# A change to a kernel

A Trainium2 kernel in raw Bass. Each change is traced through the code before it is run; then its result is given, and at the end why.

## The inputs

From the reference program:

~~~python
D_MODEL = 1024
BATCH = 1
SEQ = 1024
DEPTH = 2
DEC_BATCH = 8
DEC_SEQ = 8
PAST_LEN = 2048
PAGE_SIZE = 128
F32 = jnp.float32
N_EVEN = (DEPTH + 1) // 2
N_ODD = DEPTH // 2
GLA_HEADS = 4
GLA_DK = 64
GLA_DV = 128
GLA_GATE_RANK = 16
GLA_TAU = 16.0
GLA_CHUNK = 16
DSA_HEADS = 8
DSA_KV_HEADS = 2
DSA_GROUP = DSA_HEADS // DSA_KV_HEADS
HEAD_DIM = 64
IDX_HEADS = 8
IDX_DIM = 64
DSA_TOPK = 256
DSA_QBLOCK = 128
SWA_HEADS = 16
SWA_KV_HEADS = 4
SWA_GROUP = SWA_HEADS // SWA_KV_HEADS
WINDOW = 128
ROPE_THETA = 150000.0
D_FF = -(-8 * D_MODEL // (3 * 256)) * 256
ALPHA = (2.0 * DEPTH) ** 0.25
BETA = (8.0 * DEPTH) ** -0.25
LN_EPS = 1e-5
RMS_EPS = 1e-6
EVEN_COLS = (GLA_HEADS * GLA_DK, GLA_HEADS * GLA_DK, GLA_HEADS * GLA_DV, GLA_HEADS * GLA_DV, GLA_GATE_RANK,
             DSA_HEADS * HEAD_DIM, DSA_KV_HEADS * HEAD_DIM, DSA_KV_HEADS * HEAD_DIM,
             IDX_HEADS * IDX_DIM, IDX_DIM, IDX_HEADS)
EVEN_MIX = GLA_HEADS * GLA_DV + DSA_HEADS * HEAD_DIM
def setup_inputs(seed: int = 0) -> dict:
    key = jax.random.key(seed)
    ks = iter(jax.random.split(key, 32))
    nrm = lambda shape, scale: jax.random.normal(next(ks), shape, F32) * scale
    n_pages = PAST_LEN // PAGE_SIZE
    n_used = DEC_BATCH * n_pages
    n_pool = n_used + (n_used + 3) // 4
    perm = jax.random.permutation(next(ks), n_pool)
    page_table = perm[:n_used].reshape(DEC_BATCH, n_pages).astype(jnp.int32)
    return {
        "x_prompt": nrm((BATCH, SEQ, D_MODEL), 1.0),
        "x_sample": nrm((DEC_BATCH, DEC_SEQ, D_MODEL), 1.0),
        "cache_k": nrm((N_EVEN, n_pool, PAGE_SIZE, DSA_KV_HEADS, HEAD_DIM), 1.0),
        "cache_v": nrm((N_EVEN, n_pool, PAGE_SIZE, DSA_KV_HEADS, HEAD_DIM), 1.0),
        "cache_idx": nrm((N_EVEN, n_pool, PAGE_SIZE, IDX_DIM), 1.0),
        "state_gla": nrm((N_EVEN, DEC_BATCH, GLA_HEADS, GLA_DK, GLA_DV), 1.0),
        "state_swa_k": nrm((N_ODD, DEC_BATCH, WINDOW, SWA_KV_HEADS, HEAD_DIM), 1.0),
        "state_swa_v": nrm((N_ODD, DEC_BATCH, WINDOW, SWA_KV_HEADS, HEAD_DIM), 1.0),
        "page_table": page_table,
        "w_in_even": nrm((N_EVEN, D_MODEL, sum(EVEN_COLS)), D_MODEL ** -0.5),
        "gla_gate_w2": nrm((N_EVEN, GLA_GATE_RANK, GLA_HEADS * GLA_DK), GLA_GATE_RANK ** -0.5),
        "gla_gate_b": nrm((N_EVEN, GLA_HEADS * GLA_DK), 0.1),
        "gla_norm_g": 1.0 + nrm((N_EVEN, GLA_DV), 0.02),
        "w_out_even": nrm((N_EVEN, EVEN_MIX, D_MODEL), EVEN_MIX ** -0.5 * BETA),
        "w_in_odd": nrm((N_ODD, D_MODEL, sum(ODD_COLS)), D_MODEL ** -0.5),
        "swa_sinks": nrm((N_ODD, SWA_HEADS), 1.0),
        "w_out_odd": nrm((N_ODD, ODD_MIX, D_MODEL), ODD_MIX ** -0.5 * BETA),
        "ffn_w_gu": nrm((DEPTH, D_MODEL, 2 * D_FF), D_MODEL ** -0.5),
        "ffn_w_down": nrm((DEPTH, D_FF, D_MODEL), D_FF ** -0.5 * BETA),
        "ln_g": 1.0 + nrm((DEPTH, 2, D_MODEL), 0.02),
        "ln_b": nrm((DEPTH, 2, D_MODEL), 0.02),
    }
def setup_inputs(seed=0):
    import zlib
    import numpy as np
    out = dict(_drawn_inputs(seed))
    spreads = {}
    factors = {'gla_norm_g': 31.054,
     'swa_sinks': 8.0,
     'cache_k': 4.07,
     'cache_v': 3.288,
     'cache_idx': 3.466}
    for name, (base, spread) in spreads.items():
        noise = np.random.default_rng([zlib.crc32(name.encode()), seed]).standard_normal(out[name].shape)
        drawn = base * np.exp(spread * noise) if base else spread * noise
        out[name] = __import__('jax').numpy.asarray(drawn.astype(out[name].dtype))
    for name, factor in factors.items():
        out[name] = (out[name] * factor).astype(out[name].dtype)
    return out
~~~

## The kernel

This version passes the check below. Parts that the changes do not touch are left out, as marked.

~~~python
from contextlib import ExitStack
import math
import concourse.bass as bass
from concourse import mybir
ALU = mybir.AluOpType
ACT = mybir.ActivationFunctionType
AX_X = mybir.AxisListType.X
F32 = mybir.dt.float32
F32R = mybir.dt.float32r
BF16 = mybir.dt.bfloat16
I32 = mybir.dt.int32
U8 = mybir.dt.uint8
P = 128
D = 1024
KD = D // P
# ... lines 16 to 18 left out
NTOK = SEQ + NS
# ... lines 20 to 28 left out
D_FF = 2816
KF = D_FF // P
# ... lines 31 to 45 left out
def load_pages(eng, pages, n_pool, b, j0, j1, places, group=4):
# ... lines 47 to 53 left out
def bcast_rows(ap1d, n, parts=P):
# ... lines 55 to 88 left out
    w_v = A["w_in_even"][0].rearrange("(k p) n -> p k n", p=P)
# ... lines 90 to 108 left out
        sb = lambda n, s, d=F32: ctx.enter_context(nc.sbuf_tensor(f"ine_{n}", s, d))
        sem = lambda n: st.sem(f"ine_{n}")
        raws = [sb("w", [P, KD, NP])]
        w_hi, w_lo = sb("w_hi", [P, RING, NP], F32R), sb("w_lo", [P, RING, NP], F32R)
        x_hi, x_lo = sb("x_hi", [P, KD, NTOK], F32R), sb("x_lo", [P, KD, NTOK], F32R)
# ... lines 114 to 116 left out
        ps = ctx.enter_context(nc.psum_tensor("ine_ps", [P, 8, 512], F32))
        w_in, w_split_hi, w_split, block_done = [sem("w_in0"), sem("w_in1")], sem("w_split_hi"), sem("w_split"), sem("block_done")
# ... lines 119 to 161 left out
        def split_hi(act, c, k):
            g = KD * c + k
            if k == 0:
                act.wait_ge(w_in[side(c)], landed[c])
            if g >= RING:
                wait_block(act, g - RING)
            nc.scalar.copy(w_hi[:, g % RING, 0:width[c]], raw_of(c)[:, k, 0:width[c]]).then_inc(w_split_hi, 1)
        def split_lo(eng, subtract, c, k):
            g, n = KD * c + k, width[c]
            eng.wait_ge(w_split_hi, g + 1)
            subtract(w_lo[:, g % RING, 0:n], raw_of(c)[:, k, 0:n], w_hi[:, g % RING, 0:n].bitcast(F32), ALU.subtract).then_inc(w_split, 1)
# ... lines 173 to 300 left out
            def _(pool):
                pool.wait_ge(pin, 16)
                load_index(pool, 0, 0, PAGES, 1)
                pool.wait_ge(t_done, 2 * TILES)
                load_index(pool, 2, 0, PAGES, 1)
                wait_staged(pool)
                load_index(pool, 4, 0, PAGES, 1)
                pool.wait_ge(it_done, NQ)
                load_index(pool, 6, 0, PAGES, 1)
                pool.wait_ge(lst_done, 1)
                for f in range(2):
                    pool.dma_start(oth[NS * f:NS * f + NS, :], lst[NS * (1 - f):NS * (1 - f) + NS, :]).then_inc(oth_in, 16)
# ... lines 313 to 382 left out
            def x_part(t, j):
                i, h = j // 2, j % 2
                return t[:, 4 * h:4 * h + 4, i * P:i * P + rows(i)]
# ... lines 386 to 490 left out
        A_sb = gsb("A", [P, 2, 2, P])
# ... lines 492 to 505 left out
        silu_done, gate_done = gsem("silu_done"), gsem("gate_done")
# ... lines 507 to 911 left out
def dsa_out(nc, st, A, C, O, YTs, hT, bias_ahead):
# ... lines 913 to 916 left out
    T_GR, T_DQ, T_END = 0, 512, 1024
# ... lines 918 to 925 left out
        first, again = all_dots(S0 + 1, range(2)), all_dots(S0 + 1, range(2, 4))
# ... lines 927 to 975 left out
    with ExitStack() as ctx:
        sb = lambda n, s, d=F32: ctx.enter_context(nc.sbuf_tensor(f"dsa_{n}", s, d))
        sem = lambda n: st.sem(f"dsa_{n}")
# ... lines 979 to 986 left out
        IQ = sb("IQ", [P, RING_Q, 512])
        identb = sb("identb", [P, P], BF16)
        causal = sb("causal", [P, P])
        Pb, PT = sb("P", [P, 2, SEQ]), sb("PT", [P, 2, NT, P])
        mx, nm, sm, rs = sb("mx", [P, 2]), sb("nm", [P, 2]), sb("sm", [P, 2, NH]), sb("rs", [P, NH])
        wbuf, gb = sb("wo", [P, 2, KD, 512]), sb("gb", [P, 2, D])
        X, YT = sb("X", [P, RING_X, D]), sb("YT", [P, 2, KD, P])
        stats, mv, rstd = sb("stats", [P, NO, 12]), sb("mv", [P, NO, 2]), sb("rstd", [P, NO, 1])
        ps = ctx.enter_context(nc.psum_tensor("dsa_ps", [P, 8, 512], F32))
        gain_in = sem("gain_in")
        cin, w_in, x_in, saved = (sem("const_in"), [sem("w_in0"), sem("w_in1")], [sem(f"x_in{k}") for k in range(RING_X)],
                                  sem("x_saved"))
# ... lines 999 to 1022 left out
        with nc.Block() as block:
# ... lines 1024 to 1233 left out
            def _(act):
                def first_copy(u):
                    act.wait_ge(p7_done, pass_no[u] + 1)
                    b7, full = first_bank(u), first_bank(u).rearrange("p (a t) -> p a t", a=4)
# ... lines 1238 to 1244 left out
                def query_copy(name):
                    kind, s = name
                    act.wait_ge(t_done, number[name] + 1)
                    to = iqT[:, :, :] if kind == "iq" else qT[:, s % 2, :, :]
# ... lines 1249 to 1309 left out
                for n, (i, m) in enumerate(UNITS):
                    mine = unit_dots.get((i, m), [])
# ... lines 1312 to 1375 left out
            def _(dve):
# ... lines 1377 to 1405 left out
                def top_round(s, k):
                    t = BLOCK[s]
                    L = (t + 1) * P
                    if k == 0:
                        dve.wait_ge(dots_added, dot_no[("dots", t, 7, chunks(t) - 1)] + 1)
                        link(nc.vector.tensor_tensor(sc[:, L - P:L], sc[:, L - P:L], causal[:, :], ALU.add))
                    src = sc if k == 0 else wk
                    link(nc.vector.max(m8[:, :], src[:, 0:L]))
                    link(nc.vector.match_replace(wk[:, 0:L], m8[:, :], src[:, 0:L], TAKEN))
                    if k == 0:
                        dve.sem_inc(search_begun, 1)
                    if k == TOPK // 8 - 1:
                        nc.vector.tensor_scalar(bias[:, s % RING_B, 0:L], wk[:, 0:L], -2e38, NEG, ALU.is_ge, ALU.mult).then_inc(b_done, 1)
# ... lines 1419 to 1428 left out
                def scaled_outputs(i):
                    T = tile(i)
# ... lines 1431 to 1433 left out
                    for kv in range(2):
                        ins = nc.vector.tensor_tensor(
                            T[:, T_DQ + kv * 256:T_DQ + (kv + 1) * 256].rearrange("p (g d) -> p g d", g=4),
                            ps[:, 6, kv * 256:(kv + 1) * 256].rearrange("p (g d) -> p g d", g=4),
                            rs[:, kv::2].unsqueeze(2).to_broadcast([P, 4, HD]), ALU.mult)
                    ins.then_inc(y_done, 1)
                for h in range(2):
                    row_max(0, h)
# ... lines 1442 to 1451 stand in the diff
                    for s, k in mine[early:]:
                        top_round(s, k)
                    if m == 2:
# ... lines 1455 to 1468 left out
def dsa_sample(nc, st, A, C, O, Hs, XT, bias_ahead):
# ... lines 1470 to 1475 left out
    with ExitStack() as ctx:
        sb = lambda n, s, d=F32: ctx.enter_context(nc.sbuf_tensor(f"smp_{n}", s, d))
        sem = lambda n: st.sem(f"smp_{n}")
        pages = sb("pages", [1, NB * PAGES], I32)
        KI, IQ = sb("KI", [P, NT, W_KI]), sb("IQ", [P, AHEAD, 512])
# ... lines 1481 to 1489 left out
        Pb, PT = sb("P", [P, LK]), sb("PT", [P, PAGES + 1, P])
# ... lines 1491 to 1493 left out
        ps = ctx.enter_context(nc.psum_tensor("smp_ps", [P, 8, 512], F32))
# ... lines 1495 to 1516 left out
        def load(eng, b):
            if b >= 4:
                eng.wait_ge(kt_done, 4 * (b - 3))
            key_of = lambda j: Kp[:, b % 4, j, :].rearrange("p o c -> p (o c)")
            value_of = lambda j: Vp[:, b, j, :].rearrange("p o c -> p (o c)")
            load_pages(eng, pages, n_pool, b, 0, PAGES, [(A["cache_k"][0], key_of, k_in[b % 4]), (A["cache_v"][0], value_of, v_in[b])])
        with nc.Block() as block:
# ... lines 1524 to 1541 left out
            def _(pool):
                pool.wait_ge(pin, 16)
                for b in (1, 3, 5, 7):
                    load(pool, b)
                for p in range(NP_):
                    pool.wait_ge(y_done, p + 1)
                    for b2 in range(2):
                        pool.dma_start(bass.AP(scr_y.tensor, (2 * p + b2) * DEC_SEQ * 512, [[HD, 8], [512, DEC_SEQ], [1, HD]]),
                                       yq[64 * b2:64 * b2 + 64, p, :]).then_inc(y_out, 16)
                pool.wait_ge(y_out, 32 * NP_)
                pool.dma_start(Hs[0:NS, C_DQ:C_DQ + 512], scr_y).then_inc(y_in, 16)
                pool.wait_ge(y_in, 16)
# ... lines 1554 to 1694 left out
            def _(dve):
# ... lines 1696 to 1725 left out
                first = len([u for u in dots if u[0] == 0])
# ... lines 1727 to 1753 left out
class LayerNorm:
# ... lines 1755 to 1758 left out
        sb = lambda n, s: ctx.enter_context(nc.sbuf_tensor(f"{tag}_{n}", s, F32))
# ... lines 1760 to 1763 left out
    def load(self, eng):
        for k in range(2):
            eng.dma_start(self.gb[:, k, :], self.src[k]).then_inc(self.gb_in, 16)
    def dve_half_stats(self, i, h, link):
        link(self.nc.vector.bn_stats(self.stats[0:rows(i), i, 6 * h:6 * h + 6], self.X[0:rows(i), i, 512 * h:512 * h + 512]))
    def dve_center(self, dve, i, link):
        r, v, x = rows(i), self.nc.vector, self.X[0:rows(i), i, :]
        link(v.bn_aggr(self.mv[0:r, i, :], self.stats[0:r, i, :]))
        v.tensor_scalar(self.mv[0:r, i, 1:2], self.mv[0:r, i, 1:2], LN_EPS, None, ALU.add).then_inc(self.var_ready, 1)
        if i == 0:
            dve.wait_ge(self.gb_in, 32)
        v.scalar_tensor_tensor(out=x, in0=x, scalar=self.mv[0:r, i, 0:1], in1=self.gb[0:r, 0, :],
                               op0=ALU.subtract, op1=ALU.mult).then_inc(self.gained, 1)
# ... lines 1777 to 1787 left out
        dve.wait_ge(self.std_ready, i + 1)
        self.nc.vector.reciprocal(self.rstd[0:r, i, :], self.rstd[0:r, i, :]).then_inc(self.rstd_ready, 1)
    def pool(self, pool, i):
# ... lines 1791 to 1901 stand in the diff
    w_v = A["ffn_w_down"][l].rearrange("(k p) n -> p k n", p=P)
    order = [(c, k) for c in range(LAST - 1) for k in range(KF)]
    for k in range(KF):
        order += [(LAST - 1, k)] + ([(LAST, k - 1)] if k >= 1 else [])
    order.append((LAST, KF - 1))
    at = {ck: n for n, ck in enumerate(order)}
    groups = [(k0, min(k0 + AG, KF)) for k0 in range(0, KF, AG)]
    NG = len(groups)
    with ExitStack() as ctx:
        sb = lambda n, s, d=F32: ctx.enter_context(nc.sbuf_tensor(f"{tag}_{n}", s, d))
        sem = lambda n: st.sem(f"{tag}_{n}")
        X, raw = sb("X", [P, TILES, D]), sb("w", [P, RAW, NF])
        w_hi, w_lo = sb("w_hi", [P, KF, NF], F32R), sb("w_lo", [P, KF, NF], F32R)
        a_hi, a_lo = sb("a_hi", [P, 2, NTOK], F32R), sb("a_lo", [P, 2, NTOK], F32R)
        ps = ctx.enter_context(nc.psum_tensor(f"{tag}_ps", [P, 8, 512], F32))
        ln = LayerNorm(st, ctx, f"{tag}_ln", l, 1, X, A)
        w_in = [sem(f"w_in{q}") for q in range(RAW)]
        w_hi_done, w_split, a_hi_done, a_split = sem("w_hi_done"), sem("w_split"), sem("a_hi_done"), sem("a_split")
# ... lines 1920 to 1925 stand in the diff
            return ps[0:rows(i), (5, 0, 1)[i % 3], 0:NF]
        def wait_block(eng, c, k):
            if k == KF - 1:
                eng.wait_ge(bank_done, NB * (c + 1))
            else:
                eng.wait_ge(block_done, (KF - 1) * c + k + 1)
        def wait_a_slot(eng, n):
            if n >= KF * LAST + 2:
                eng.wait_ge(unit_done, n - 2 - KF * LAST + 1)
            elif n >= 2:
                wait_block(eng, (n - 2) // KF, (n - 2) % KF)
# ... lines 1937 to 1939 left out
        with nc.Block() as block:
            @block.sync
            def _(sp):
                for n, (c, k) in enumerate(order):
                    if n >= RAW:
                        sp.wait_ge(w_split, n - RAW + 1)
                    sp.dma_start(raw[:, n % RAW, :], w_v[:, k, NF * c:NF * c + NF]).then_inc(w_in[n % RAW], 16)
                    if n == RAW:
                        ln.load(sp)
                for i in range(TILES):
                    sp.wait_ge(ln.norm_done, i + 1)
                    sp.dma_start(y_out(i), X[0:rows(i), i, :]).then_inc(stored, 16)
                sp.wait_ge(stored, 16 * TILES)
# ... lines 1953 to 2002 left out
            def _(act):
                def w_part(c, k):
                    n = at[(c, k)]
                    act.wait_ge(w_in[n % RAW], 16 * (n // RAW + 1))
                    if c >= 1:
                        wait_block(act, c - 1, k)
                    nc.scalar.copy(w_hi[:, k, :], raw[:, n % RAW, :]).then_inc(w_hi_done, 1)
                def tile_split(i, g):
# ... lines 2011 to 2013 left out
                    nc.scalar.copy(tile_part(a_hi, n % 2, i, g), aT[:, k0:k1, i * P:i * P + rows(i)]).then_inc(a_hi_done, 1)
# ... lines 2015 to 2019 left out
                                       ps[:, 6 + j % 2, :].rearrange("p (k t) -> p k t", k=4)[:, :, 0:r]).then_inc(t_copied, 1)
                for c in range(LAST):
                    for k in range(KF):
# ... lines 2023 to 2028 stand in the diff
                for i in range(TILES):
                    for g in range(NG):
                        tile_split(i, g)
                        if i == 0 and g == 1:
                            w_part(LAST, KF - 1)
# ... lines 2034 to 2037 left out
                    if XT is not None and i >= 3:
# ... lines 2039 to 2042 left out
                if XT is not None:
                    for i in range(TILES - 3, TILES):
# ... lines 2045 to 2050 stand in the diff
                    ln.pool(pool, i)
            @block.vector
            def _(dve):
                link = chained(dve, dch)
                def add(c, i, src):
                    xs = X[0:rows(i), i, NF * c:NF * c + NF]
                    nc.vector.scalar_tensor_tensor(out=xs, in0=xs, scalar=ALPHA, in1=src, op0=ALU.mult,
                                                   op1=ALU.add).then_inc(added, 1)
                def w_part(c, k):
                    n = at[(c, k)]
                    dve.wait_ge(w_hi_done, n + 1)
                    nc.vector.tensor_tensor(w_lo[:, k, :], raw[:, n % RAW, :], w_hi[:, k, :].bitcast(F32),
                                            ALU.subtract).then_inc(w_split, 1)
                def tile_split(i, g):
# ... lines 2065 to 2067 left out
                    nc.vector.tensor_tensor(tile_part(a_lo, n % 2, i, g), aT[:, k0:k1, i * P:i * P + rows(i)],
                                            tile_part(a_hi, n % 2, i, g).bitcast(F32), ALU.subtract).then_inc(a_split, 1)
# ... lines 2070 to 2114 left out
def odd_in_projection(nc, st, C, w, XT, H):
# ... lines 2116 to 2120 left out
    w_v = w.rearrange("(k p) n -> p k n", p=P)
    with ExitStack() as ctx:
        sb = lambda n, s, d=F32, **kw: ctx.enter_context(nc.sbuf_tensor(f"{tag}_{n}", s, d, **kw))
        sem = lambda n: st.sem(f"{tag}_{n}")
        raw = sb("w", [P, KD, NP])
        w_hi, w_lo = sb("w_hi", [P, RING, NP], F32R), sb("w_lo", [P, RING, NP], F32R)
        x_hi, x_lo = sb("x_hi", [P, KD, NTOK], F32R), sb("x_lo", [P, KD, NTOK], F32R)
        cs, sn = sb("cos", [P, TILES, 32]), sb("sin", [P, TILES, 32])
        xc, xs = sb("xc", [P, TILES, 4, 2, 32]), sb("xs", [P, 2, 4, 2, 32])
        ps = ctx.enter_context(nc.psum_tensor(f"{tag}_ps", [P, 8, 512], F32))
        w_in, w_split_hi, w_split, block_done = sem("w_in"), sem("w_split_hi"), sem("w_split"), sem("block_done")
# ... lines 2132 to 2145 left out
            def _(sp):
                for c in range(NCH):
                    if c >= 1:
                        sp.wait_ge(w_split, KD * c)
                    for a, b, n in chunks[c]:
                        sp.dma_start(raw[:, :, a:a + n], w_v[:, :, b:b + n]).then_inc(w_in, 16)
                    if c == 0:
                        sp.dma_start(cs[:, :, :], C["cos"]).then_inc(cin, 16)
                        sp.dma_start(sn[:, :, :], C["sin"]).then_inc(cin, 16)
# ... lines 2155 to 2185 left out
            def _(act):
                for c in range(NCH):
                    for k in range(KD):
                        if c == 0:
                            nc.scalar.copy(x_hi[:, k, :], XT[:, k, :]).then_inc(x_split_hi, 1)
                        g = KD * c + k
                        if k == 0:
                            act.wait_ge(w_in, landed[c])
                        if g >= RING:
                            wait_block(act, g - RING)
                        nc.scalar.copy(w_hi[:, g % RING, :], raw[:, k, :]).then_inc(w_split_hi, 1)
                        if k == RING - 1 and c >= 1:
                            copy_out(act, nc.scalar.copy, 0, act_evac, c - 1)
                copy_out(act, nc.scalar.copy, 0, act_evac, NCH - 1)
# ... lines 2200 to 2246 left out
def swa_out(nc, st, A, C, O, H, YTs, hT):
# ... lines 2248 to 2271 left out
    with ExitStack() as ctx:
        sb = lambda n, s, d=F32: ctx.enter_context(nc.sbuf_tensor(f"odd_{n}", s, d))
        sem = lambda n: st.sem(f"odd_{n}")
        wbuf, gb = sb("w", [P, 2, KD, 512]), sb("gb", [P, 2, D])
        X = sb("X", [P, 4, D])
# ... lines 2277 to 2281 left out
        Pb, PT, YT = sb("P", [P, 2, 4, 2 * P]), sb("PT", [P, 2, 8, P]), sb("YT", [P, 2, KD, P])
        ps = ctx.enter_context(nc.psum_tensor("odd_ps", [P, 8, 512], F32))
        gain_in = sem("gain_in")
        cin, w_in, x_in, saved, stored = (sem("const_in"), [sem("w_in0"), sem("w_in1")], [sem(f"x_in{k}") for k in range(4)],
                                          sem("x_saved"), sem("stored"))
# ... lines 2287 to 2289 left out
        o_done, y_done, mm_done, added = sem("o"), sem("y"), sem("mm_done"), sem("added")
# ... lines 2291 to 2532 left out
            def _(pool):
                pool.wait_ge(gain_in, 32)
                for j in range(NO):
                    r = rows(out_tile[j])
                    pool.wait_ge(scaled, j + 1)
                    nc.gpsimd.tensor_tensor(X[0:r, j % 4, :], X[0:r, j % 4, :], gb[0:r, 1, :], ALU.add).then_inc(norm_done, 1)
# ... lines 2539 to 2629 left out
def swa_sample(nc, st, A, C, O, H, XT):
    NB, NK = DEC_BATCH, P + DEC_SEQ
    scr = nc.dram_tensor("scratch_ys", (NS, D), F32, kind="Internal").ap()
    T = H[:, NT, :]
    with ExitStack() as ctx:
        sb = lambda n, s, d=F32: ctx.enter_context(nc.sbuf_tensor(f"sws_{n}", s, d))
        sem = lambda n: st.sem(f"sws_{n}")
# ... lines 2637 to 2642 left out
        Pb, PT = sb("P", [P, NB, NK]), sb("PT", [P, NB, P])
        PTn = sb("PTn", [DEC_SEQ, NB, P])
        yq, Y = sb("yq", [P, NB, HD]), sb("Y", [NS, D])
        ps = ctx.enter_context(nc.psum_tensor("sws_ps", [P, 8, 512], F32))
# ... lines 2647 to 2653 left out
        with nc.Block() as block:
# ... lines 2655 to 2753 left out
            def _(dve):
# ... lines 2755 to 2766 left out
                nc.vector.tensor_scalar(es[:, :], nm[:, :], sink[:, 0:1], None, ALU.add).then_inc(m_done, 1)
# ... lines 2768 to 2773 left out
                for kv in range(4):
                    r, v = slice(32 * kv, 32 * kv + 32), kv % 2
                    ins = nc.vector.tensor_tensor(
                        yq[r, :, :], ps[r, 0:2, :].rearrange("p c (b d) -> p (c b) d", b=4)[:, :, v * HD:(v + 1) * HD],
                        rs[r, :].unsqueeze(2).to_broadcast([32, NB, HD]), ALU.mult)
                ins.then_inc(y_done, 1)
# ... lines 2780 to 2790 stand in the diff
    with ExitStack() as rest_of_a:
        rest_of_a.enter_context(nc.sbuf_tensor("aT0_rest", [P, KF - KD, NTOK], F32, side="right"))
        ffn_down(nc, st, A, 0, "ffn0d", aT, XT, y_out)
    st.end_phase()
    return XT, place
def rest(nc, st, A, C, O, hT, hs):
# ... lines 2797 to 2801 left out
    hs = ExitStack()
    with ExitStack() as mix:
        H = mix.enter_context(nc.sbuf_tensor("H1", [P, TILES, SCOLS], F32))
        odd_in_projection(nc, st, C, A["w_in_odd"][0], XT, H)
        place.close()
        hT = hs.enter_context(nc.sbuf_tensor("hT_odd", [P, KD, NTOK], F32, side="right"))
        YTs = mix.enter_context(nc.sbuf_tensor("YT_sample", [P, KD, NS], F32))
        swa_sample(nc, st, A, C, O, H, YTs)
        st.end_phase()
        swa_out(nc, st, A, C, O, H, YTs, hT)
# ... lines 2812 to 2822 stand in the diff
class State:
    def __init__(self, nc, ctx):
        self.nc, self.ctx = nc, ctx
# ... lines 2826 to 2831 stand in the diff
        self.phase_sems.append(s)
        return s
    def end_phase(self):
# ... lines 2835 to 2837 left out
    def sbuf(self, name, shape, dt=F32):
        return self.ctx.enter_context(self.nc.sbuf_tensor(name, shape, dt))
def build(nc, A, C, O):
    with ExitStack() as ctx:
        st = State(nc, ctx)
        st.ident = st.sbuf("ident", [P, P])
# ... lines 2844 to 2846 left out
            def _(sp):
                sp.dma_start(st.ident[:, :], C["ident"]).then_inc(s_c, 16)
                sp.wait_ge(s_c, 16)
# ... lines 2850 to 2854 left out
        with ExitStack() as mix:
            Hs = mix.enter_context(nc.sbuf_tensor("Hs", [P, C_END], F32))
            with ExitStack() as mixp:
                H = mixp.enter_context(nc.sbuf_tensor("H", [P, NT, C_DK], F32))
# ... lines 2859 to 2864 left out
        hs = ExitStack()
        hT = hs.enter_context(nc.sbuf_tensor("hT_even", [P, KD, NTOK], F32))
# ... lines 2867 to 2876 left out
def shape_constants():
# ... lines 2878 to 2892 left out
    sp = np.zeros((64, 4, 128), np.float32)
# ... lines 2894 to 2903 left out
    a, k2 = np.arange(128)[:, None], np.arange(256)[None, :]
# ... lines 2905 to 2913 left out
def kernel(**inputs):
# ... lines 2915 to 2919 left out
    arrays, A, C, O = {}, {}, {}, []
    for name in _INS:
        a = _np.ascontiguousarray(inputs[name])
        arrays[f"in_{name}_dram"] = a
        A[name] = nc.dram_tensor(f"in_{name}_dram", a.shape, _mybir.dt.from_np(a.dtype), kind="ExternalInput").ap()
# ... lines 2925 to 2933 left out
~~~

## The check

Each version is built for the chip and then run in the instruction-level simulator with its race detector on. The run must end, and the outputs must be finite and agree with the reference within bounds. A version can fail by a data race, a semaphore race, a deadlock, NaN or inf, wrong values, a read of memory that it has not written, or a refusal by the build. The simulator fills memory that was never written with NaN and refuses most reads of bytes that still belong to an earlier tile. The race detector takes semaphore waits and drains, with what follows from them, as order. Queue order serves between TensorE's matmuls and transposes, except in the row-tile case below; on another engine it does not order a compute instruction's write after an earlier compute instruction's read, whatever the distance. It also counts as data races, when nothing orders them, two engines on one PSUM bank and 32-partition quadrant, reads included; two matmuls from different row tiles of one tiling mode into one bank and quadrant; and two Pool instructions in which different Q7 cores both read or both write the same 16 partitions, the cores being counted from each operand's start partition. A wait on an engine's compute instruction covers its earlier compute instructions. Most reads of SBUF or PSUM bytes last written under another tensor's name are refused, padding included.

## Change 1, to the kernel above

~~~diff
--- before.py
+++ after.py
@@ -1442,10 +1442,10 @@
                 for n, (i, m) in enumerate(UNITS):
                     mine = searches.get((i, m), [])
                     early = len(mine) // 2
+                    for s, k in mine[:early]:
+                        top_round(s, k)
                     if m == 0 and i >= 1:
                         scaled_outputs(i - 1)
-                    for s, k in mine[:early]:
-                        top_round(s, k)
                     if n + 1 < len(UNITS):
                         for h in range(2):
                             row_max(UNITS[n + 1][0], 2 * UNITS[n + 1][1] + h)
@@ -1791,111 +1791,275 @@
         r, x = rows(i), self.X[0:rows(i), i, :]
         pool.wait_ge(self.scaled, i + 1)
         self.nc.gpsimd.tensor_tensor(x, x, self.gb[0:r, 1, :], ALU.add).then_inc(self.norm_done, 1)
-TOKC = [(0, 384), (384, 384), (768, 320)]
 NF = 256
-def ffn_up(nc, st, w, tag, h_hi, h_lo, aT, hT):
+HALF_T = NTOK // 2
+TOK2 = HALF_T // 2
+KH = KD // 2
+def ffn_up(nc, st, w, tag, side):
+    S_B11, S_B21, S_T1, S_T2, S_T3, S_T4, S_B22 = range(7)
+    X_A11, X_A12, X_S1, X_S2, X_S3, X_A22, X_S4 = range(7)
     w_v = w.rearrange("(k p) n -> p k n", p=P)
     with ExitStack() as ctx:
         sem = lambda n: st.sem(f"{tag}_{n}")
-        raw = ctx.enter_context(nc.sbuf_tensor(f"{tag}_raw", [P, 2, KD, P], F32))
-        w_hi = ctx.enter_context(nc.sbuf_tensor(f"{tag}_whi", [P, 2, KD, P], F32R))
-        w_lo = ctx.enter_context(nc.sbuf_tensor(f"{tag}_wlo", [P, 2, KD, P], F32R))
-        sg = ctx.enter_context(nc.sbuf_tensor(f"{tag}_sg", [P, 3, 384], F32))
-        ps = ctx.enter_context(nc.psum_tensor(f"{tag}_ps", [P, 3, 2, 512], F32))
-        w_in, w_split_hi, w_split = ([sem(f"{n}{k}") for k in range(2)] for n in ("w_in", "w_split_hi", "w_split"))
-        mm_done = [sem("gate_done"), sem("up_done")]
-        silu_done, prod_done = sem("silu_done"), sem("prod_done")
-        h_hi_done, h_split = sem("h_hi_done"), sem("h_split")
+        sb = lambda n, s, d=F32: ctx.enter_context(nc.sbuf_tensor(f"{tag}_{n}", s, d, side=side))
+        def plain_and_low():
+            shapes = (("q", [P, KD, NTOK]), ("e", [P, 3, KH, HALF_T]), ("wlo", [P, 2, 7, KH, P]))
+            with ExitStack() as plain:
+                full = [plain.enter_context(nc.sbuf_tensor(f"{tag}_{n}_full", d, F32, side=side)) for n, d in shapes]
+            return full, [sb(n, d, F32R) for n, d in shapes]
+        (q, e, w_t), (q_lo, e_lo, w_lo) = plain_and_low()
+        x_hi = sb("x_hi", [P, 7, KH, HALF_T], F32R)
+        raw = sb("raw", [P, 2, 2, KD, P])
+        w_hi = sb("whi", [P, 2, 7, KH, P], F32R)
+        x1, u2, u3, sg2 = sb("x1", [P, HALF_T]), sb("u2", [P, 2, HALF_T]), sb("u3", [P, 2, HALF_T]), sb("sg2", [P, HALF_T])
+        ps = ctx.enter_context(nc.psum_tensor(f"{tag}_ps", [P, 6, 512], F32))
+        w_in, a_out = [sem(f"w_in{k}") for k in range(2)], [sem(f"a_out{k}") for k in range(2)]
+        t_made, hi_done, lo_done, mm_done = sem("t_made"), sem("whi_done"), sem("wlo_done"), sem("product_done")
+        copied, gate1, gate2 = sem("copied"), sem("gate1_done"), sem("gate2_done")
+        sum1, sum2, sum3, prod1, prod2 = (sem(n) for n in ("sum1_done", "sum2_done", "sum3_done", "prod1_done", "prod2_done"))
+        xhi_done, xlo_done = [sem(f"xhi{o}") for o in range(7)], [sem(f"xlo{o}") for o in range(7)]
+        s1_made, s2_made, s3_made, s4_made = (sem(n) for n in ("s1_made", "s2_made", "s3_made", "s4_made"))
+        top, bottom = slice(0, HALF_T), slice(HALF_T, NTOK)
+        a11, a12 = (lambda k: q[:, k, top]), (lambda k: q[:, KH + k, top])
+        a21, a22 = (lambda k: q[:, k, bottom]), (lambda k: q[:, KH + k, bottom])
+        full = {X_A11: a11, X_A12: a12, X_S1: lambda k: e[:, 2, k, :], X_S2: a11, X_S3: a21, X_A22: a22, X_S4: a12}
+        low = {X_A11: lambda k: e_lo[:, 0, k, :], X_A12: lambda k: e_lo[:, 1, k, :], X_S1: lambda k: e_lo[:, 2, k, :],
+               X_S2: lambda k: q_lo[:, k, top], X_S3: lambda k: q_lo[:, k, bottom], X_A22: lambda k: q_lo[:, KH + k, bottom],
+               X_S4: lambda k: q_lo[:, KH + k, top]}
+        A_BANK, B_BANK, C_BANK = 0, 2, 4
+        PRODUCTS = [(S_B11, X_A11, A_BANK), (S_B21, X_A12, C_BANK), (S_T1, X_S1, B_BANK), (S_T2, X_S2, A_BANK),
+                    (S_T3, X_S3, A_BANK), (S_T4, X_A22, A_BANK), (S_B22, X_S4, B_BANK)]
+        hs = lambda h: slice(TOK2 * h, TOK2 * h + TOK2)
+        def weight(j, s):
+            b = j % 2
+            if s == S_B11:
+                return raw[:, b, 0, 0:KH, :]
+            if s == S_B21:
+                return raw[:, b, 0, KH:KD, :]
+            if s == S_B22:
+                return raw[:, b, 1, KH:KD, :]
+            return w_t[:, b, s, :, :]
+        def product_end(j, s, h):
+            return 14 * j + 2 * s + h + 1
+        def t_sums(j):
+            b = j % 2
+            b11, b21, b12, b22 = raw[:, b, 0, 0:KH, :], raw[:, b, 0, KH:KD, :], raw[:, b, 1, 0:KH, :], raw[:, b, 1, KH:KD, :]
+            T = lambda s: w_t[:, b, s, :, :]
+            return [(T(S_T1), b12, b11), (T(S_T2), b22, T(S_T1)), (T(S_T3), b22, b12), (T(S_T4), b21, T(S_T2))]
+        def make_t_sums(eng, op, j):
+            eng.wait_ge(w_in[j % 2], 32 * (j // 2 + 1))
+            for n, (out, x, y) in enumerate(t_sums(j)):
+                if j >= 2:
+                    eng.wait_ge(mm_done, product_end(j - 2, S_T1 + n, 1))
+                if n == 1 or n == 3:
+                    eng.wait_ge(t_made, 4 * j + n - (n == 3))
+                op.tensor_tensor(out, x, y, ALU.subtract).then_inc(t_made, 1)
         with nc.Block() as block:
             @block.sync
             def _(sp):
-                def load(ff, k2):
-                    sp.dma_start(raw[:, k2, :, :], w_v[:, :, bass.ds(ff * P + k2 * D_FF, P)]).then_inc(w_in[k2], 16)
-                load(0, 0)
-                load(0, 1)
-                with sp.Fori(1, KF) as ff:
-                    for k2 in range(2):
-                        sp.wait_ge(w_split[k2], ff)
-                        load(ff, k2)
+                def load(j):
+                    for g in range(2):
+                        sp.dma_start(raw[:, j % 2, g, :, :],
+                                     w_v[:, :, g * D_FF + j * P:g * D_FF + j * P + P]).then_inc(w_in[j % 2], 16)
+                load(0)
+                load(1)
+                for j in range(KF):
+                    if j + 2 < KF:
+                        sp.wait_ge(lo_done, 7 * (j + 1))
+                        load(j + 2)
+                    sp.wait_ge(prod2, 2 * (j + 1))
+                    sp.dma_start(st.a_dram[j, :, HALF_T:NTOK], u3[:, j % 2, :]).then_inc(a_out[j % 2], 16)
+                    sp.wait_ge(prod1, 2 * (j + 1))
+                    sp.dma_start(st.a_dram[j, :, 0:HALF_T], u2[:, j % 2, :]).then_inc(a_out[j % 2], 16)
+                for b in range(2):
+                    sp.wait_ge(a_out[b], 32 * (KF // 2))
             @block.tensor
             def _(pe):
-                def body(ff, first):
-                    for k2 in range(2):
-                        pe.wait_ge(w_split[k2], ff + 1)
-                        for t, (t0, n) in enumerate(TOKC):
-                            if not first:
-                                pe.wait_ge((silu_done, prod_done)[k2], ff * 3 + (t - 2))
-                            for k in range(KD):
-                                if first and k2 == 0:
-                                    pe.wait_ge(h_split, KD * t + k + 1)
-                                parts = ((w_hi, h_hi), (w_hi, h_lo), (w_lo, h_hi))
-                                for j, (wp, hp) in enumerate(parts):
-                                    last = nc.tensor.matmul(ps[:, t, k2, 0:n], wp[:, k2, k, :], hp[:, k, t0:t0 + n],
-                                                            start=(k == 0 and j == 0), stop=(k == KD - 1 and j == 2))
-                            last.then_inc(mm_done[k2], 1)
-                body(0, True)
-                with pe.Fori(1, KF) as ff:
-                    body(ff, False)
+                for j in range(KF):
+                    for s, x, bank in PRODUCTS:
+                        pe.wait_ge(lo_done, 7 * j + s + 1)
+                        for h in range(2):
+                            if s == S_T2:
+                                pe.wait_ge(copied, 6 * j + h + 1)
+                            elif s == S_T3:
+                                pe.wait_ge(copied, 6 * j + 2 + h + 1)
+                            elif s == S_T4:
+                                pe.wait_ge(copied, 6 * j + 4 + h + 1)
+                            elif s == S_B22:
+                                pe.wait_ge(sum2, 2 * j + h + 1)
+                            elif j >= 1 and s == S_B11:
+                                pe.wait_ge(gate2, 2 * (j - 1) + h + 1)
+                            elif j >= 1 and s == S_B21:
+                                pe.wait_ge(sum1, 2 * (j - 1) + h + 1)
+                            elif j >= 1 and s == S_T1:
+                                pe.wait_ge(sum3, 2 * (j - 1) + h + 1)
+                            begins = s in (S_B11, S_B21, S_T1)
+                            for k in range(KH):
+                                if j == 0 and h == 0:
+                                    pe.wait_ge(xlo_done[x], k + 1)
+                                wh, wl = w_hi[:, j % 2, s, k, :], w_lo[:, j % 2, s, k, :]
+                                xh, xl = x_hi[:, x, k, hs(h)], low[x](k)[:, hs(h)]
+                                for n, (wp, xp) in enumerate(((wh, xh), (wh, xl), (wl, xh))):
+                                    last = nc.tensor.matmul(ps[:, bank + h, 0:TOK2], wp, xp, start=(begins and k == 0 and n == 0),
+                                                            stop=(k == KH - 1 and n == 2), skip_group_check=True)
+                            last.then_inc(mm_done, 1)
             @block.scalar
             def _(act):
-                def split_hi(ff, k2, first):
-                    act.wait_ge(w_in[k2], ff * 16 + 16)
-                    if not first:
-                        act.wait_ge(mm_done[k2], ff * 3)
-                    nc.scalar.copy(w_hi[:, k2, :, :], raw[:, k2, :, :]).then_inc(w_split_hi[k2], 1)
-                def body(ff, first, last):
-                    for t, (t0, n) in enumerate(TOKC):
-                        act.wait_ge(mm_done[0], ff * 3 + (t + 1))
-                        if not first:
-                            act.wait_ge(prod_done, ff * 3 + (t - 2))
-                        nc.scalar.activation(sg[:, t, 0:n], ps[:, t, 0, 0:n], ACT.Silu).then_inc(silu_done, 1)
-                    if not last:
-                        split_hi(ff + 1, 0, False)
-                        split_hi(ff + 1, 1, False)
-                def h_part(t):
-                    t0, n = TOKC[t]
-                    for k in range(KD):
-                        nc.scalar.copy(h_hi[:, k, t0:t0 + n], hT[:, k, t0:t0 + n]).then_inc(h_hi_done, 1)
-                split_hi(0, 0, True)
-                h_part(0)
-                split_hi(0, 1, True)
-                h_part(1)
-                h_part(2)
-                body(0, True, False)
-                with act.Fori(1, KF - 1) as ff:
-                    body(ff, False, False)
-                body(KF - 1, False, True)
+                def w_part(j, s):
+                    act.wait_ge(w_in[j % 2], 32 * (j // 2 + 1))
+                    if j >= 2:
+                        act.wait_ge(mm_done, product_end(j - 2, s, 1))
+                    if S_T1 <= s <= S_T4:
+                        act.wait_ge(t_made, 4 * j + s - S_T1 + 1)
+                    nc.scalar.copy(w_hi[:, j % 2, s, :, :], weight(j, s)).then_inc(hi_done, 1)
+                def x_part(x, made=None):
+                    for k in range(KH):
+                        if made is not None:
+                            act.wait_ge(made, k + 1)
+                        nc.scalar.copy(x_hi[:, x, k, :], full[x](k)).then_inc(xhi_done[x], 1)
+                def take(j, s, to):
+                    for h in range(2):
+                        act.wait_ge(mm_done, product_end(j, s, h))
+                        nc.scalar.copy(to[:, hs(h)], ps[:, A_BANK + h, 0:TOK2]).then_inc(copied, 1)
+                def gate_one(j):
+                    for h in range(2):
+                        act.wait_ge(sum1, 2 * j + h + 1)
+                        nc.scalar.activation(x1[:, hs(h)], x1[:, hs(h)], ACT.Silu).then_inc(gate1, 1)
+                def gate_two(j):
+                    if j >= 1:
+                        act.wait_ge(prod2, 2 * j)
+                    for h in range(2):
+                        act.wait_ge(mm_done, product_end(j, S_T4, h))
+                        nc.scalar.activation(sg2[:, hs(h)], ps[:, A_BANK + h, 0:TOK2], ACT.Silu).then_inc(gate2, 1)
+                w_part(0, S_B11)
+                x_part(X_A11)
+                w_part(0, S_B21)
+                x_part(X_A12)
+                w_part(0, S_T1)
+                x_part(X_S1, s1_made)
+                w_part(0, S_T2)
+                x_part(X_S2, s2_made)
+                w_part(0, S_T3)
+                x_part(X_S3, s3_made)
+                x_part(X_A22)
+                w_part(0, S_T4)
+                w_part(0, S_B22)
+                for j in range(KF):
+                    more = j + 1 < KF
+                    if j >= 1:
+                        act.wait_ge(prod1, 2 * j)
+                    take(j, S_B11, x1)
+                    if more:
+                        w_part(j + 1, S_B11)
+                        w_part(j + 1, S_B21)
+                    gate_one(j)
+                    if more:
+                        w_part(j + 1, S_T1)
+                        w_part(j + 1, S_T2)
+                    if j >= 2:
+                        act.wait_ge(a_out[j % 2], 32 * (j // 2))
+                    take(j, S_T2, u2[:, j % 2, :])
+                    if j == 0:
+                        x_part(X_S4, s4_made)
+                    if more:
+                        w_part(j + 1, S_T3)
+                    take(j, S_T3, u3[:, j % 2, :])
+                    if more:
+                        w_part(j + 1, S_T4)
+                        w_part(j + 1, S_B22)
+                    gate_two(j)
+            @block.gpsimd
+            def _(pool):
+                for k in range(KH):
+                    nc.gpsimd.tensor_tensor(full[X_S1](k), a21(k), a22(k), ALU.add).then_inc(s1_made, 1)
+                    pool.wait_ge(s1_made, k + 1)
+                    nc.gpsimd.tensor_tensor(full[X_S3](k), a11(k), a21(k), ALU.subtract).then_inc(s3_made, 1)
+                for k in range(KH):
+                    pool.wait_ge(xhi_done[X_A22], k + 1)
+                    nc.gpsimd.tensor_tensor(low[X_A22](k), a22(k), x_hi[:, X_A22, k, :].bitcast(F32),
+                                            ALU.subtract).then_inc(xlo_done[X_A22], 1)
+                for j in range(KF):
+                    if j + 1 < KF:
+                        make_t_sums(pool, nc.gpsimd, j + 1)
+                    for h in range(2):
+                        pool.wait_ge(gate2, 2 * j + h + 1)
+                        pool.wait_ge(sum2, 2 * j + h + 1)
+                        nc.gpsimd.tensor_tensor(u3[:, j % 2, hs(h)], u3[:, j % 2, hs(h)], sg2[:, hs(h)], ALU.mult).then_inc(prod2, 1)
+                    for h in range(2):
+                        pool.wait_ge(gate1, 2 * j + h + 1)
+                        pool.wait_ge(sum3, 2 * j + h + 1)
+                        nc.gpsimd.tensor_tensor(u2[:, j % 2, hs(h)], u2[:, j % 2, hs(h)], x1[:, hs(h)], ALU.mult).then_inc(prod1, 1)
+                pool.wait_ge(prod1, 2 * KF)
             @block.vector
             def _(dve):
-                def split_lo(ff, k2):
-                    dve.wait_ge(w_split_hi[k2], ff + 1)
-                    nc.vector.tensor_tensor(w_lo[:, k2, :, :], raw[:, k2, :, :], w_hi[:, k2, :, :].bitcast(F32),
-                                            ALU.subtract).then_inc(w_split[k2], 1)
-                def body(ff, last):
-                    if not last:
-                        split_lo(ff + 1, 0)
-                    for t, (t0, n) in enumerate(TOKC):
-                        dve.wait_ge(silu_done, ff * 3 + (t + 1))
-                        dve.wait_ge(mm_done[1], ff * 3 + (t + 1))
-                        nc.vector.tensor_tensor(aT[:, bass.ds(ff, 1), t0:t0 + n].rearrange("p o n -> p (o n)"),
-                                                sg[:, t, 0:n], ps[:, t, 1, 0:n], ALU.mult).then_inc(prod_done, 1)
-                    if not last:
-                        split_lo(ff + 1, 1)
-                def h_part(t):
-                    t0, n = TOKC[t]
-                    for k in range(KD):
-                        dve.wait_ge(h_hi_done, KD * t + k + 1)
-                        nc.vector.tensor_tensor(h_lo[:, k, t0:t0 + n], hT[:, k, t0:t0 + n], h_hi[:, k, t0:t0 + n].bitcast(F32),
-                                                ALU.subtract).then_inc(h_split, 1)
-                split_lo(0, 0)
-                h_part(0)
-                split_lo(0, 1)
-                h_part(1)
-                h_part(2)
-                with dve.Fori(0, KF - 1) as ff:
-                    body(ff, False)
-                body(KF - 1, True)
-                dve.wait_ge(prod_done, 3 * KF)
+                def w_part(j, s):
+                    dve.wait_ge(hi_done, 7 * j + s + 1)
+                    if s == S_T1 or s == S_T2:
+                        dve.wait_ge(t_made, 4 * j + (2 if s == S_T1 else 4))
+                    nc.vector.tensor_tensor(w_lo[:, j % 2, s, :, :], weight(j, s),
+                                            w_hi[:, j % 2, s, :, :].bitcast(F32), ALU.subtract).then_inc(lo_done, 1)
+                def x_part(x, after=None):
+                    for k in range(KH):
+                        dve.wait_ge(xhi_done[x], k + 1)
+                        if after is not None:
+                            dve.wait_ge(after, k + 1)
+                        nc.vector.tensor_tensor(low[x](k), full[x](k), x_hi[:, x, k, :].bitcast(F32),
+                                                ALU.subtract).then_inc(xlo_done[x], 1)
+                def first_sums(j):
+                    for h in range(2):
+                        dve.wait_ge(copied, 6 * j + h + 1)
+                        dve.wait_ge(mm_done, product_end(j, S_B21, h))
+                        nc.vector.tensor_tensor(x1[:, hs(h)], x1[:, hs(h)], ps[:, C_BANK + h, 0:TOK2], ALU.add).then_inc(sum1, 1)
+                def second_sums(j):
+                    for h in range(2):
+                        dve.wait_ge(copied, 6 * j + 4 + h + 1)
+                        u = u3[:, j % 2, hs(h)]
+                        nc.vector.tensor_tensor(u, u, ps[:, B_BANK + h, 0:TOK2], ALU.add).then_inc(sum2, 1)
+                def third_sums(j):
+                    for h in range(2):
+                        dve.wait_ge(mm_done, product_end(j, S_B22, h))
+                        u = u2[:, j % 2, hs(h)]
+                        nc.vector.tensor_tensor(u, u, ps[:, B_BANK + h, 0:TOK2], ALU.add).then_inc(sum3, 1)
+                w_part(0, S_B11)
+                x_part(X_A11)
+                w_part(0, S_B21)
+                x_part(X_A12)
+                make_t_sums(dve, nc.vector, 0)
+                for k in range(KH):
+                    dve.wait_ge(s3_made, k + 1)
+                    dve.wait_ge(xlo_done[X_A11], k + 1)
+                    nc.vector.tensor_tensor(full[X_S2](k), full[X_S1](k), a11(k), ALU.subtract).then_inc(s2_made, 1)
+                w_part(0, S_T1)
+                x_part(X_S1, s2_made)
+                first_sums(0)
+                for k in range(KH):
+                    dve.wait_ge(s2_made, k + 1)
+                    dve.wait_ge(xlo_done[X_A12], k + 1)
+                    nc.vector.tensor_tensor(full[X_S4](k), a12(k), full[X_S2](k), ALU.subtract).then_inc(s4_made, 1)
+                w_part(0, S_T2)
+                x_part(X_S2, s4_made)
+                w_part(0, S_T3)
+                x_part(X_S3)
+                w_part(0, S_T4)
+                w_part(0, S_B22)
+                x_part(X_S4)
+                for j in range(KF):
+                    more = j + 1 < KF
+                    if more:
+                        w_part(j + 1, S_B11)
+                        w_part(j + 1, S_B21)
+                    if j >= 1:
+                        first_sums(j)
+                    if more:
+                        w_part(j + 1, S_T1)
+                        w_part(j + 1, S_T2)
+                        w_part(j + 1, S_T3)
+                    second_sums(j)
+                    if more:
+                        w_part(j + 1, S_T4)
+                        w_part(j + 1, S_B22)
+                    third_sums(j)
+                dve.wait_ge(sum3, 2 * KF)
 def ffn_down(nc, st, A, l, tag, aT, XT, y_out, place=None):
     NCH, NB, RAW, AG = D // NF, (TILES + 1) // 2, 8, 8
     LAST = NCH - 1
@@ -1920,6 +2084,7 @@
         block_done, bank_done, unit_done = sem("block_done"), sem("bank_done"), sem("unit_done")
         added, t_done, t_copied, dch = sem("added"), sem("transposed"), sem("copied"), sem("dve_step")
         stored, x_in = sem("stored"), sem("x_in")
+        a_in = [sem(f"a_in{k}") for k in range(KF)]
         def acc(i):
             return ps[0:rows(i), i // 2, (i % 2) * NF:(i % 2 + 1) * NF]
         def last_acc(i):
@@ -2023,6 +2188,8 @@
                         n = KF * c + k
                         w_part(c, k)
                         wait_a_slot(act, n)
+                        if c == 0:
+                            act.wait_ge(a_in[k], 16)
                         nc.scalar.copy(a_hi[:, n % 2, :], aT[:, k, :]).then_inc(a_hi_done, 1)
                         if c == LAST - 1 and k >= 1:
                             w_part(LAST, k - 1)
@@ -2045,6 +2212,8 @@
                         copy_t(i)
             @block.gpsimd
             def _(pool):
+                for k in range(KF):
+                    pool.dma_start(aT[:, k, :], st.a_dram[k]).then_inc(a_in[k], 16)
                 pool.dma_start(X[:, 0:NT, :], st.x_dram[0:SEQ, :].rearrange("(i p) c -> p i c", p=P)).then_inc(x_in, 16)
                 pool.dma_start(X[0:NS, NT, :], st.x_dram[SEQ:NTOK, :]).then_inc(x_in, 16)
                 for i in range(TILES):
@@ -2780,11 +2949,8 @@
 def even_end(nc, st, A, hT, hs, y_out):
     at = ExitStack()
     hs.close()
-    h_lo = hs.enter_context(nc.sbuf_tensor("h0_lo", [P, KD, NTOK], F32R))
-    h_hi = hs.enter_context(nc.sbuf_tensor("h0_hi", [P, KD, NTOK], F32R))
+    ffn_up(nc, st, A["ffn_w_gu"][0], "ffn0u", "left")
     aT = at.enter_context(nc.sbuf_tensor("aT0", [P, KF, NTOK], F32, side="right"))
-    ffn_up(nc, st, A["ffn_w_gu"][0], "ffn0u", h_hi, h_lo, aT, hT)
-    hs.close()
     at.close()
     place = ExitStack()
     XT = place.enter_context(nc.sbuf_tensor("XT_odd", [P, KD, NTOK], F32, side="right"))
@@ -2812,11 +2978,8 @@
         st.end_phase()
     at = ExitStack()
     hs.close()
-    h_lo = hs.enter_context(nc.sbuf_tensor("h1_lo", [P, KD, NTOK], F32R, side="right"))
-    h_hi = hs.enter_context(nc.sbuf_tensor("h1_hi", [P, KD, NTOK], F32R, side="right"))
+    ffn_up(nc, st, A["ffn_w_gu"][1], "ffn1u", "right")
     aT = at.enter_context(nc.sbuf_tensor("aT1", [P, KF, NTOK], F32))
-    ffn_up(nc, st, A["ffn_w_gu"][1], "ffn1u", h_hi, h_lo, aT, hT)
-    hs.close()
     ffn_down(nc, st, A, 1, "ffn1d", aT, None, y_rows)
     at.close()
     st.end_phase()
@@ -2826,6 +2989,7 @@
         self.x_dram = nc.dram_tensor("scratch_x", (NTOK, D), F32, kind="Internal").ap()
         self.h_dram = nc.dram_tensor("scratch_h", (SEQ, C_END - C_GR), F32, kind="Internal").ap()
         self.bias_dram = nc.dram_tensor("scratch_bias", (P, LH), BF16, kind="Internal").ap()
+        self.a_dram = nc.dram_tensor("scratch_a", (KF, P, NTOK), F32, kind="Internal").ap()
         self.phase_sems = []
     def sem(self, name):
         s = self.nc.alloc_semaphore(name=name)
~~~

### Trace

1. The diff in order.
 - `dsa_out` DVE: `top_round` for the early searches moves ahead of `scaled_outputs(i - 1)`. It touches `sc`, `wk`, `m8`, bank 6 and `y_done`.
 - `ffn_up` is rewritten as a seven-product scheme. It loses the parameters `h_hi, h_lo, aT, hT` and gains `side`. New buffers are `q`, `e`, `w_t` and their F32R twins, plus `x_hi`, `raw`, `w_hi`, `x1`, `u2`, `u3`, `sg2` and six PSUM banks. There are about 30 semaphores.
 - `ffn_down` gains `a_in[k]` and the loads of `aT` from `st.a_dram`.
 - `even_end` and `rest` drop `h_lo`/`h_hi`, call `hs.close()` and then `ffn_up`, and only afterwards allocate `aT`.
 - `State` gains `a_dram` of shape (22, 128, 1088).

2. The `dsa_out` move. Does the earlier search starve something that waits on `y_done`? `top_round` waits for another engine only at k == 0, on `dots_added`. `scaled_outputs` ends in `y_done`. Which dots follow PE work behind `y_done` stands in omitted lines, so this hunk cannot be closed in full. The printed lines show no cycle.

3. Space in `ffn_up`, bytes per partition with NTOK = 1024 + 64 = 1088 and HALF_T = 544.
 - `q` 8·1088·4 = 34816; `e` 3·4·544·4 = 26112; `wlo` 2·7·4·128·4 = 28672.
 - `x_hi` 7·4·544·4 = 60928; `raw` 2·2·8·128·4 = 16384; `whi` 28672.
 - `x1` 2176, `u2` 4352, `u3` 4352, `sg2` 2176.
 - The sum is 208640. With `ident` (512) it is 209152, against about 208 KiB. That leaves about 3,700 bytes if nothing else is live. Other persistent tensors, if any, are in omitted lines. No refusal follows from what is printed.

4. The twin allocation. `plain_and_low` enters `q_full`, `e_full` and `wlo_full` as F32 and closes them. It then enters `q`, `e` and `wlo` as F32R in the same order, from the same base and with equal sizes. Each plain handle therefore covers the same bytes as its F32R twin under another name. Every read now needs its last writer under the same name, which is tested per slot.
 - `w_t`: T1 to T4 are written by `op.tensor_tensor(out, x, y, ...)` under the full name and read by `weight`. `w_lo` then overwrites them and PE reads `w_lo`. DVE's in-place low for T1 waits `t_made` 4j+2, so T2 has already read T1. For T2 it waits 4j+4, so T4 has read T2. The next T write, for j+2, follows `product_end(j, S, 1)`. This closes.
 - `e[:, 2]`: Pool writes S1. ACT reads it for `x_hi`, and DVE reads it for S2. `x_part(X_S1, s2_made)` then writes `e_lo`. This closes.
 - `e_lo[:, 0]` and `e_lo[:, 1]` are written before PE reads them, by `xlo_done`. This closes.

5. The same question for `q`: who writes it before its first read? The first readers are
 - ACT: `x_part(X_A11)` with `full[X_A11](k)` = `q[:, k, top]`;
 - Pool: `tensor_tensor(full[X_S1](k), a21(k), a22(k), ALU.add)` with `q[:, k, bottom]` and `q[:, 4 + k, bottom]`.
 
 The writes under the `q_full` name are S2 into a11 (DVE, after `s3_made` and `xlo_done`), S3 into a21 (Pool, after the S1 addition) and S4 into a12 (DVE). All three come after reads of the same region, and a22 is never written under this name. No DMA in `ffn_up` targets `q`: `sp.dma_start` fills only `raw` and stores `u2`/`u3`. The whole function is in the diff, so no omitted line inside it can write `q`.

6. Could the bytes be valid through `hT`? `hT_even` (default side) and `hT_odd` (right) are [P, KD, NTOK], exactly the shape of `q`. `hs.close()` frees them, and `ffn_up(..., "left")` or `(..., "right")` allocates `q_full` first on that side. The intent is that `q` lands on the old `hT`. In the best case the addresses coincide and the values are right, but the bytes were last written under `hT_even`, whereas the read is made as `ffn0u_q_full`. The check says "Most reads of SBUF or PSUM bytes last written under another tensor's name are refused, padding included". In the other case the bytes are some other tensor's or unwritten, which is refused as well.

7. Did the earlier version do the same? It also called `hs.close()` and laid `h_lo`/`h_hi` there, but its reads went through the handle `hT` itself (`hT[:, k, t0:t0 + n]`), so the reading name was the writing name. The change drops that handle from the call. The suspicion is therefore not closed by the old code and stands as a failure. It meets the very first data instructions of `ffn0u`: ACT's A11 copy after its weight part, or Pool's first addition, which waits on nothing.

8. Remaining places, start-up order.
 - DVE runs `first_sums(0)` before `w_part(0, S_T2)`. It needs `copied` ≥ 1 and 2, which come from ACT's `take(0, S_B11, x1)` after all of ACT's start-up parts. Those wait only on `s1_made`, `s2_made`, `s3_made`, `w_in` and `t_made`, all produced earlier by Pool and DVE. PE needs `lo_done` 1 and 2 for the first two products, and both are done by then. No cycle.
 - `x_part(X_S4, s4_made)` on ACT follows the T2 take. T2 needs `lo_done` 4 and S2's low parts, which DVE makes after S4. No cycle.

9. Banks and accumulation. Products T2, T3 and T4 accumulate on bank 0 + h without `start`, each after `copied` shows that ACT has read the previous sum. Bank 2 + h gets T1 and then S4·B22 after `sum2`. Bank 4 + h is read by `first_sums`. `start` falls on the first matmul of each bank and j. Per the Trainium skill (PSUM page), a matmul without `first_mm` adds where the bit is set, and here the bits are set by the same j's first product. The next B11 waits `gate2`, B21 waits `sum1` and T1 waits `sum3`. No two engines share a bank unordered.

10. Stores and reloads, j = 0, 1, 2, 21. `w_in[j % 2]` reaches 32·(j//2 + 1), and `load(j + 2)` follows `lo_done` 7(j+1). Reuse of `u2` for j = 2 waits `a_out[0]` ≥ 32, which is both stores of j = 0. The final wait of 32·11 on each `a_out` covers all 22 pairs. `ffn_down` then loads `aT[:, k, :]` under the `aT` name, with `a_in[k]` ≥ 16 ahead of ACT's read. These close.

11. Weighing. The scheme is consistently ordered as far as printed. Space is tight and not fully visible. The one certain fault, on every schedule and in the first instructions of `ffn_up`, is that `q` is read with no write under its name; the data sits there only as `hT_even`. The forecast is a refused read in the first feed-forward phase.

Verdict before the run: it reads memory that it has not written, or goes out of bounds (chance of passing: 8 in 100).

### Result

The version read memory that it had not written, or went out of bounds.

~~~text
RuntimeError: Attempt to read data for sbuf tensor ffn0u_q_full (id: 116) accessed memory that's potentially conflicting with
  - hT_even (line 3030, 
~~~

## Trying a fix

Steps 5 and 6 found it: the refused read of `ffn0u_q_full` (id 116) is `q`, whose bytes `hT_even` (allocated at line 3030; the message is cut there) wrote. Plain accesses must use the live `hT` handle, in both calls, with `q_lo` kept over it.

~~~diff
--- before.py
+++ after.py
@@ -1796,5 +1796,5 @@
 TOK2 = HALF_T // 2
 KH = KD // 2
-def ffn_up(nc, st, w, tag, side):
+def ffn_up(nc, st, w, tag, side, q):
     S_B11, S_B21, S_T1, S_T2, S_T3, S_T4, S_B22 = range(7)
     X_A11, X_A12, X_S1, X_S2, X_S3, X_A22, X_S4 = range(7)
@@ -1808,5 +1808,5 @@
                 full = [plain.enter_context(nc.sbuf_tensor(f"{tag}_{n}_full", d, F32, side=side)) for n, d in shapes]
             return full, [sb(n, d, F32R) for n, d in shapes]
-        (q, e, w_t), (q_lo, e_lo, w_lo) = plain_and_low()
+        (_, e, w_t), (q_lo, e_lo, w_lo) = plain_and_low()
         x_hi = sb("x_hi", [P, 7, KH, HALF_T], F32R)
         raw = sb("raw", [P, 2, 2, KD, P])
@@ -2950,5 +2950,5 @@
     at = ExitStack()
     hs.close()
-    ffn_up(nc, st, A["ffn_w_gu"][0], "ffn0u", "left")
+    ffn_up(nc, st, A["ffn_w_gu"][0], "ffn0u", "left", hT)
     aT = at.enter_context(nc.sbuf_tensor("aT0", [P, KF, NTOK], F32, side="right"))
     at.close()
@@ -2979,5 +2979,5 @@
     at = ExitStack()
     hs.close()
-    ffn_up(nc, st, A["ffn_w_gu"][1], "ffn1u", "right")
+    ffn_up(nc, st, A["ffn_w_gu"][1], "ffn1u", "right", hT)
     aT = at.enter_context(nc.sbuf_tensor("aT1", [P, KF, NTOK], F32))
     ffn_down(nc, st, A, 1, "ffn1d", aT, None, y_rows)
~~~

First reads and the in-place S2, S3 and S4 sums now share the name `hT`; `q_lo` overwrites each region only after its last plain read. No space or semaphore is added, since the `q_full` placeholder stays for placement. The risk is that `q_lo` does not start exactly at `hT`, or that a later fault in the new scheme was hidden. The old code also read `hT` after `hs.close()`, which favours a pass. Chance of passing: 80 in 100.

The patched version passed the check.

The run confirms that with `hT` as the reading handle both `ffn_up` phases pass; the patched version was not run on a chip. If `q_full` starts where `hT` did, the program does the same as before and only the name check is quieted. Nothing of the change is given up. "Live" is false: `hs.close()` precedes both calls. "Must" is too strong, since a copy into `q` would also supply a writer.

## Why change 1 failed

The check decides the case: most reads of bytes last written under another tensor's name are refused. Before the change the function also ran after `hs.close()`, but read `hT[:, k, t0:t0 + n]`, so writer and reader shared a name.

If `q_full` starts where `hT_even` did, as equal shapes and the stack order make likely, the same bytes are read before and after, so the repair changes only the name and a chip would be unharmed. The exact addresses are not printed.

The trace in hindsight. The forecast was right; steps 5 to 7 decided it and hold. One detail of step 8 is false: `w_in` is raised by the loads that `sp.dma_start` issues, not by Pool or DVE; the order it argues is unaffected, since those loads for j = 0 wait on nothing. The space doubt of step 3 is settled for the patched version, which keeps the same allocations and was built. The start-up, bank and store orders of steps 8 to 10 stand unchanged in that version and passed the check. Step 2 rested on left-out lines; its order also passed.

To carry over. When a change lays a new tensor over one whose stack was just closed and means to inherit its data, look for a write under the new name before the first read; otherwise most reads through the new handle are refused, and the old handle can do the reading.
